# A change to a kernel

A Trainium2 kernel in Tile. Each change is traced through the code before it is run; then its result is given, and at the end why.

## The inputs

From the reference program:

~~~python
D_MODEL = 1024
BATCH = 1
SEQ = 256
DEPTH = 2
MIX_WIDTH = D_MODEL
ATTN_WIDTH = MIX_WIDTH // 2
HGRN_WIDTH = MIX_WIDTH - ATTN_WIDTH
HEAD_DIM = 64
N_ATTN_HEADS = ATTN_WIDTH // HEAD_DIM
HGRN_EXPAND = 64
N_HGRN_HEADS = HGRN_WIDTH // HGRN_EXPAND
HGRN_VDIM = HGRN_WIDTH // N_HGRN_HEADS
DILATED_PATTERNS = ((128, 1), (512, 4), (2048, 16))
ATTN_BLOCK = 128
HGRN_CHUNK = 64
ROPE_THETA = 10000.0
N_EXPERTS = 16
N_GROUPS = 4
EXPERTS_PER_GROUP = N_EXPERTS // N_GROUPS
TOP_K = 2
D_FF_EXPERT = 512
RMS_EPS = 1e-6
IN_COLS = 3 * ATTN_WIDTH + 4 * HGRN_WIDTH
kernel_name = 'hybrid_dilated_attn_hgrn2_grouped_moe_adaln'
_drawn_inputs = setup_inputs
def setup_inputs(seed: int = 0) -> dict:
    key = jax.random.key(seed)
    ks = jax.random.split(key, 16)
    D, E, F = D_MODEL, N_EXPERTS, D_FF_EXPERT
    offsets = jax.random.randint(ks[2], (BATCH, 1), 0, 1024, dtype=jnp.int32)
    positions = (offsets + jnp.arange(SEQ, dtype=jnp.int32)[None, :]).astype(jnp.int32)
    return {
        'x': jax.random.normal(ks[0], (BATCH, SEQ, D), jnp.float32),
        'c': jax.random.normal(ks[1], (BATCH, D), jnp.float32),
        'positions': positions,
        'w_in': jax.random.normal(ks[3], (DEPTH, D, IN_COLS), jnp.float32) * D ** -0.5,
        'w_out': jax.random.normal(ks[4], (DEPTH, MIX_WIDTH, D), jnp.float32) * MIX_WIDTH ** -0.5,
        'attn_norm': 1.0 + 0.05 * jax.random.normal(ks[5], (DEPTH, ATTN_WIDTH), jnp.float32),
        'hgrn_norm': 1.0 + 0.05 * jax.random.normal(ks[6], (DEPTH, HGRN_WIDTH), jnp.float32),
        'lb_params': 0.5 * jax.random.normal(ks[7], (DEPTH, HGRN_WIDTH), jnp.float32),
        'ada_w': jax.random.normal(ks[8], (DEPTH, D, 6 * D), jnp.float32) * (0.5 * D ** -0.5),
        'ada_b': 0.02 * jax.random.normal(ks[9], (DEPTH, 6 * D), jnp.float32),
        'w_router': jax.random.normal(ks[10], (D, E), jnp.float32) * D ** -0.5,
        'b_router': 0.01 * jax.random.normal(ks[11], (E,), jnp.float32),
        'w_gate': jax.random.normal(ks[12], (DEPTH, E, D, F), jnp.float32) * D ** -0.5,
        'w_up': jax.random.normal(ks[13], (DEPTH, E, D, F), jnp.float32) * D ** -0.5,
        'w_down': jax.random.normal(ks[14], (DEPTH, E, F, D), jnp.float32) * F ** -0.5,
        'final_norm': 1.0 + 0.05 * jax.random.normal(ks[15], (D,), jnp.float32),
    }
def setup_inputs(seed=0):
    import zlib
    import numpy as np
    out = dict(_drawn_inputs(seed))
    spreads = {}
    factors = {'hgrn_norm': 2.862, 'lb_params': 4.71}
    for name, (base, spread) in spreads.items():
        noise = np.random.default_rng([zlib.crc32(name.encode()), seed]).standard_normal(out[name].shape)
        drawn = base * np.exp(spread * noise) if base else spread * noise
        out[name] = __import__('jax').numpy.asarray(drawn.astype(out[name].dtype))
    for name, factor in factors.items():
        out[name] = (out[name] * factor).astype(out[name].dtype)
    return out
~~~

## The kernel

This version passes the check below. Parts that the changes do not touch are left out, as marked.

~~~python
from contextlib import ExitStack, nullcontext
import concourse.bass as bass
import concourse.tile as tile
from concourse import mybir
from concourse._compat import with_exitstack
from concourse.bass_isa import ReduceOp
F32 = mybir.dt.float32
I32 = mybir.dt.int32
F32R = mybir.dt.float32r
AF = mybir.ActivationFunctionType
ALU = mybir.AluOpType
AX = mybir.AxisListType
P = 128
D = 1024
S = 256
L = 2
NE = 16
FF = 512
EPS = 1e-6
BIG = 1000.0
SHARES = ((96, 32), (96, 32), (96, 32), (64, 64), (64, 64), (64, 64))
NF = 4
NV = NE - NF
GF = NF // 2
MIX_SLOTS = 8
MOE_EXTRA = 7
SPLIT_BUFS = 4
TWO_PI = 6.283185307179586
C_ID = 0
C_ONE = 128
C_INVF = 256
C_INC = 288
C_EARLY = 292
C_BIAS = 292
C_U = 676
C_IOTA = 804
C_LM = 1060
C_LO = 1508
C_LIM = 1524
C_KEY = 1540
C_NUM = 1556
C_CAP = 1572
C_POW = 1588
C_N = 1604
class Ring:
    def __init__(self, tc, pool, nslots):
        self.nc = tc.nc
        self.free = []
        self.extra = set()
        self.bound = 0
        self.gate = 0
        self.specs = []
        self.issued = []
        self.n_issued = 0
        self.count = 0
        self.add(pool, nslots)
    def add(self, pool, n, extra=False):
        for _ in range(n):
            self.lend(pool, f"w{self.count}", extra)
            self.count += 1
    def lend(self, pool, tag, extra=True):
        self.free.append((pool, tag))
        if extra:
            self.extra.add((pool, tag))
    def pump(self):
        while self.n_issued < len(self.specs):
            keys = [k for k in self.free if self.n_issued < self.bound or k not in self.extra]
            if not keys or self.n_issued >= self.gate:
                break
            key = keys[0]
            self.free.remove(key)
            pool, tag = key
            label, width, src = self.specs[self.n_issued]
            t = pool.tile([P, 2048], F32, tag=tag, name=f"{tag}_{self.n_issued}")
            v = t.rearrange("p (a b) -> p a b", b=width)
            self.nc.sync.dma_start(v, src() if callable(src) else src)
            self.issued.append((key, label, v))
            self.n_issued += 1
    def drop_extra(self):
        assert all(k in self.free for k in self.extra)
        self.free = [k for k in self.free if k not in self.extra]
        self.extra = set()
    def take(self, label):
        for i, (key, lab, v) in enumerate(self.issued):
            if lab == label:
                del self.issued[i]
                return key, v
        raise KeyError(label)
    def release(self, key):
        self.free.append(key)
        self.pump()
HF, HQ, AQ, AK, AV, HI, HG = 4, 3, 0, 1, 2, 5, 6
@with_exitstack
def tile_trunk(ctx: ExitStack, tc: tile.TileContext, x, c, positions, w_in, w_out, attn_norm,
# ... lines 95 to 97 left out
    pe, ve, ac, gp = nc.tensor, nc.vector, nc.scalar, nc.gpsimd
    cp = ctx.enter_context(tc.tile_pool(name="cp", bufs=1))
    mp = ctx.enter_context(tc.tile_pool(name="mp", bufs=1))
    wp = ctx.enter_context(tc.tile_pool(name="wp", bufs=1))
    pp = ctx.enter_context(tc.tile_pool(name="pp", bufs=2, space=bass.MemoryType.PSUM))
    ps_n = [0]
    def psum(tag):
        ps_n[0] += 1
        return pp.tile([P, 512], F32, tag=tag, name=f"{tag}_{ps_n[0]}")
    ring = Ring(tc, wp, MIX_SLOTS)
    lp = ctx.enter_context(tc.tile_pool(name="lp", bufs=1))
    def spec8(label, src):
        v = src.rearrange("(p j) f -> p j f", j=8)
        return [(label + (h,), 512, v[:, 4 * h:4 * h + 4, :]) for h in range(2)]
    def spec4(label, src, perm):
        v = src.rearrange(perm, p=P)
        return [(label + (h,), 1024, v[:, 2 * h:2 * h + 2, :]) for h in range(2)]
    def add_ada(l, b):
        ring.specs += spec8(("ada", l, b), ada_w[l, :, b * 512:(b + 1) * 512])
    ORDER = (HF, HQ, AQ, AK, AV, HI, HG)
    ADA_AFTER = {HF: (4,), HQ: (), AQ: (5,), AK: (6,), AV: (7,), HI: (8,), HG: (9,)}
    ROUTES = (("pe",) * 6, ("pe","pe","pe","pe","ve","ve"))
    COL_AFTER = {HF: (), HQ: (), AQ: (0,), AK: (1,), AV: (2,), HI: (3,), HG: ()}
    expert = {}
    def expert_spec(nm, w, l, g, i, h):
        def src():
            if g < GF:
                v = w[l, 2 * g + i]
            else:
                v = w[l, bass.ds(expert[l](g, i), 1)].rearrange("o a b -> (o a) b")
            if nm == "d":
                return v.rearrange("(p j) d -> p j d", j=4)[:, :, 512 * h:512 * h + 512]
            return v.rearrange("(p j) f -> p j f", j=8)[:, 4 * h:4 * h + 4, :]
        return ((nm, l, g, i, h), 512, src)
# ... lines 132 to 155 left out
    cs = cp.tile([P, C_N], F32, name="cs")
    X = cp.tile([P, 2, D], F32, name="X")
    cT = cp.tile([P, 8], F32, name="cT")
    brow = cp.tile([P, 512], F32, name="brow")
    posi = cp.tile([P, 2], I32, name="posi")
    wr = cp.tile([P, 8, NE], F32, name="wr")
    br = cp.tile([P, NE], F32, name="br")
    prow = cp.tile([32, P], F32, name="prow")
    pcol = cp.tile([P, 24], F32, name="pcol")
# ... lines 165 to 167 left out
    ring.gate = 2
# ... lines 169 to 171 left out
    ring.gate = 4
# ... lines 173 to 178 left out
    ring.gate = 8
# ... lines 180 to 184 left out
    ring.gate = gates[0]
    lbp = pcol[:, 0:8].rearrange("p (l g) -> p l g", l=L)
    gains = pcol[:, 8:24].rearrange("p (k l g) -> p k l g", k=2, l=L)
    ident = cs[:, C_ID:C_ID + 128]
    abias = cs[:, C_BIAS:C_BIAS + 384]
    umat = cs[:, C_U:C_U + 128]
    ones = cs[:, C_ONE:C_ONE + 128]
# ... lines 192 to 202 left out
    mhalf = cp.tile([P, 4], F32, name="mhalf")
    gp.memset(mhalf, -0.5)
    cact = cp.tile([P, 8], F32, name="cact")
    cz = cp.tile([P, 8, 32], F32, name="cz")
    gp.memset(cz, 0.0)
    ac.activation(cact, cT, AF.Sigmoid)
    ve.tensor_tensor(cact, cact, cT, op=ALU.mult)
    ve.tensor_copy(cz[:, :, 0], cact)
    lb = cp.tile([P, L, 4], F32, name="lb")
    oml = cp.tile([P, L, 4], F32, name="oml")
    def lower_bounds():
# ... lines 214 to 216 left out
        tmp4 = cp.tile([P, 4], F32, name="tmp4")
        mx4 = cp.tile([P, 4], F32, name="mx4")
# ... lines 219 to 230 left out
    cosf = cp.tile([P, 2, 64], F32, name="cosf")
    sinf = cp.tile([P, 2, 64], F32, name="sinf")
    def rope_tables():
        posf = cp.tile([P, 2], F32, name="posf")
        ang = cp.tile([P, 2, 32], F32, name="ang")
        kk = cp.tile([P, 2, 32], F32, name="kk")
        ve.tensor_copy(posf, posi)
        for tt in range(2):
# ... lines 239 to 241 left out
        ve.tensor_scalar(kk, kk, magic, None, op0=ALU.subtract)
# ... lines 243 to 247 left out
        ac.activation(kk, ang, AF.Sin, scale=0.5)
        ve.tensor_tensor(kk, kk, kk, op=ALU.mult)
# ... lines 250 to 252 left out
    mcol = cp.tile([P, 4, 8], F32, name="mcol")
    modB = {}
    ssum = cp.tile([P, 4], F32, name="ssum")
    rstd = cp.tile([P, 4], F32, name="rstd")
    def rsqrt_of(dst, src, n):
        gp.tensor_scalar(dst, src, 1.0 / n, EPS, op0=ALU.mult, op1=ALU.add)
        return gp.tensor_tensor(dst, dst, mhalf[:, :dst.shape[1]], op=ALU.pow)
    def ada_rows(l, b, tag):
        ps = psum(tag)
        for r in range(2):
            key, w = ring.take(("ada", l, b, r))
            for t in range(4):
                pe.matmul(ps[32 * t:32 * t + 32, :], cz[:, r * 4 + t, :], w[:, t, :], start=(r == 0), stop=(r == 1),
                          tile_position=(0, 32 * t))
            ring.release(key)
        acc = mp.tile([P, 512], F32, tag="acc", name=f"acc{l}_{b}")
        k = l * 12 + b
        ve.scalar_tensor_tensor(acc, brow, ident[:, k:k + 1], ps, op0=ALU.mult, op1=ALU.add)
        return acc
    def ada_init(l, b, tag, eng):
        acc = mp.tile([P, 512], F32, tag=tag, name=f"{tag}{l}_{b}")
        k = l * 12 + b
        eng.tensor_scalar(acc, brow, ident[:, k:k + 1], None, op0=ALU.mult)
        return acc
    def ada_rows_ve(l, b, out):
        acc = ada_init(l, b, "accn", ve)
        for r in range(2):
            key, w = ring.take(("ada", l, b, r))
            for t in range(4):
                j = r * 4 + t
                ve.scalar_tensor_tensor(acc, w[:, t, :], cact[:, j:j + 1], acc, op0=ALU.mult, op1=ALU.add)
                if t == 3:
                    ring.release(key)
                yield
        out.append(acc)
    def ada_rows_ap(l, b, out):
        acc = ada_init(l, b, "acc", gp)
        for r in range(2):
            key, w = ring.take(("ada", l, b, r))
            for t in range(4):
                j = r * 4 + t
                ac.activation(w[:, t, :], w[:, t, :], AF.Copy, scale=cact[:, j:j + 1])
                gp.tensor_tensor(acc, acc, w[:, t, :], op=ALU.add)
                if t == 3:
                    ring.release(key)
                yield
        out.append(acc)
    def ada_col(b, acc, tag):
        pst = psum(tag)
        w, half = {0: 0, 1: 1, 3: 2, 4: 3}[b // 2], b % 2
        av = acc.rearrange("k (m e) -> k m e", e=8)
        hs = slice(64 * half, 64 * half + 64)
        for j in range(8):
            pe.matmul(pst[hs, j:j + 1], av[:, :, j], ones[:, 0:1], start=True, stop=True,
                      tile_position=(0, 64 * half))
        ve.tensor_copy(mcol[hs, w, :], pst[hs, 0:8])
    def ada_cols(l):
        prev = None
        for b in range(4):
            acc = ada_rows(l, b, "at")
            if prev is not None:
                ada_col(*prev, "mm")
            prev = (b, acc)
        ada_col(*prev, "mm")
    def ada_block(l, b, route, spread):
        w, half = b // 2 - 2, b % 2
        if half == 0:
            if w == 1:
                pair = mp.tile([P, 2, D], F32, tag="mod12", name=f"mod12_{l}")
                modB[1], modB[2] = pair[:, 0, :], pair[:, 1, :]
            elif w != 2:
                modB[w] = mp.tile([P, D], F32, tag="mod0", name=f"mod{w}_{l}")
        if route == "pe":
            acc = ada_rows(l, b, "at")
            yield
        else:
            box = []
            yield from (ada_rows_ap if route == "ap" else ada_rows_ve)(l, b, box)
            acc = box[0]
        dst = modB[w][:, half * 512:(half + 1) * 512]
        if spread == "pe":
            ps = psum("at")
            pe.matmul(ps, ones, acc, start=True, stop=True)
            ac.activation(dst, ps, AF.Copy)
        else:
            gp.partition_all_reduce(dst, acc, P, ReduceOp.add)
        if w in (1, 2):
            ada_col(b, acc, "at")
        yield
    nrm = cp.tile([P, 2], F32, name="nrm")
    nsum = cp.tile([P, 2, 2], F32, name="nsum")
    def square_half(tt, hf):
        junk = mp.tile([P, 512], F32, tag="acc", name="junk")
        ac.activation(junk, X[:, tt, hf * 512:(hf + 1) * 512], AF.Square, accum_out=nsum[:, tt, hf:hf + 1])
    def norm_scale():
        ve.tensor_reduce(nrm, nsum, axis=AX.X, op=ALU.add)
        return rsqrt_of(nrm, nrm, D)
    def norm_all():
        for tt in range(2):
            for hf in range(2):
                square_half(tt, hf)
        return norm_scale()
    def rms_stat(junk, tt):
        ac.activation(junk, X[:, tt, :], AF.Square, accum_out=ssum[:, tt:tt + 1])
        rsqrt_of(rstd[:, tt:tt + 1], ssum[:, tt:tt + 1], D)
    halves = ((0, 64, 0), (64, 128, 1))
    def mixing(l, sp, carry, scaled):
        xh = mp.tile([P, 2, D], F32, tag="h", name=f"xh{l}")
        pss = [psum(t) for t in ("tr", "tr", "hg", "hg")]
        for tt in range(2):
# ... lines 363 to 370 left out
        F = sp.tile([P, 4, S], F32, tag="F", name="F")
        K = sp.tile([P, 4, S], F32, tag="K", name="K")
        Q = sp.tile([P, 4, 2, S], F32, tag="Q", name="Q")
        VG = mp.tile([P, 2048], F32, tag="h", name=f"VG{l}")
        Vh = VG[:, 0:1024].rearrange("p (t e) -> p t e", t=2)
        G = VG[:, 1024:2048].rearrange("p (g t) -> p g t", g=4)
        V = sp.tile([P, 2, 512], F32, tag="V", name="V")
        QT = sp.tile([P, 4, 2, S], F32, tag="QT", name="QT")
        KT = sp.tile([P, 4, S], F32, tag="KT", name="KT")
        ST0 = sp.tile([P, 8, S], F32, tag="ST0", name="ST0")
        ST1 = sp.tile([P, 8, P], F32, tag="ST1", name="ST1")
# ... lines 382 to 390 left out
        held = {}
        n_split = [0]
        def split_next():
# ... lines 394 to 397 left out
            lab, j, c0, last = pieces[i]
            if lab not in held:
                held[lab] = ring.take(lab)
            key, wt = held[lab]
            src = wt[:, j, c0:c0 + 512]
            hi = lp.tile([P, 512], F32R, tag="whi", bufs=SPLIT_BUFS, name="whi")
            lo = lp.tile([P, 512], F32R, tag="wlo", bufs=SPLIT_BUFS, name="wlo")
            ac.activation(hi, src, AF.Copy)
            (gp if i % 3 == 2 and 3 < i < 56 else ve).tensor_tensor(lo, src, hi.bitcast(F32), op=ALU.subtract)
            splits.append((hi, lo))
            if last:
                ring.release(key)
        def next_split(ahead=True):
            if not splits:
                split_next()
            r = splits.pop(0)
            if ahead:
                split_next()
            return r
        for _ in range(SPLIT_BUFS - 1):
            split_next()
        hH = lp.tile([P, 8, S], F32R, tag="hH", name="hH")
        hL = lp.tile([P, 8, S], F32R, tag="hL", name="hL")
        for j in range(8):
            ps = pss[j // 2][:, (j % 2) * 256:(j % 2) * 256 + 256]
            sc_, sh_ = mcol[:, 1, j:j + 1], mcol[:, 0, j:j + 1]
            t_ = lp.tile([P, S], F32, tag="rt1", bufs=2, name="t32")
            ac.activation(hH[:, j, :], ps, AF.Identity, scale=sc_, bias=sh_)
            ve.scalar_tensor_tensor(t_, ps, sc_, hH[:, j, :].bitcast(F32), op0=ALU.mult, op1=ALU.subtract)
            ve.tensor_scalar(hL[:, j, :], t_, sh_, None, op0=ALU.add)
        def mm3(ps, aH, aL, bH, bL, first, last):
            pe.matmul(ps, aH, bH, start=first, stop=False)
            pe.matmul(ps, aH, bL, start=False, stop=False)
            pe.matmul(ps, aL, bH, start=False, stop=last)
        def chan_major():
            pss = [psum("mm"), psum("mm")]
            for j in range(8):
                hi, lo = next_split()
                for cg in range(4):
                    cc = slice(cg * 128, (cg + 1) * 128)
                    o = pss[cg // 2][:, (cg % 2) * 256:(cg % 2) * 256 + 256]
                    mm3(o, hi[:, cc], lo[:, cc], hH[:, j, :], hL[:, j, :], j == 0 and cg % 2 == 0, j == 7 and cg % 2 == 1)
                if j < 7:
                    yield None
            yield [ps.rearrange("p (i t) -> p i t", i=2) for ps in pss]
        def tok_major():
            pss = [psum("mm"), psum("mm")]
            for j in range(8):
                hi, lo = next_split()
                for tt in range(2):
                    tk = slice(tt * 128, (tt + 1) * 128)
                    mm3(pss[tt], hH[:, j, tk], hL[:, j, tk], hi, lo, j == 0, j == 7)
                if j < 7:
                    yield None
            yield pss
        def rotary_store(pss, which):
            raws = []
            for tt in range(2):
                t1 = lp.tile([P, 8, 64], F32, tag="rt1", bufs=2, name="rt1")
                ac.activation(t1, pss[tt].rearrange("p (h e) -> p h e", e=64), AF.Copy)
                raws.append(t1)
            for tt in range(2):
                t1 = raws[tt]
                t2 = sp.tile([P, 8, 64], F32, tag="rt2", bufs=2, name="rt2")
# ... lines 462 to 512 left out
        def rotaries():
            for which in range(2):
                while len(state.get("rot", ())) <= which:
                    yield
                for _ in state["rot"][which]:
                    yield
            state["qk"] = True
        def hgrn_scores():
# ... lines 521 to 536 left out
            for lv in range(7):
                h = 1 << lv
                nb = 64 // h
                ntot = sp.tile([P, 4, S // (2 * h)], F32, tag=f"tot{lv}", name=f"tot{lv}") if lv < 6 else None
# ... lines 541 to 574 left out
        AT = sp.tile([P, 4, S], F32, tag="AT", name="AT")
        rng = ((0, 128), (128, 384))
        def attention():
# ... lines 578 to 581 left out
            def finish(hh, sc, po):
                cg, hd = hh // 2, hh % 2
                pt = psum("tr")
                for i in range(3):
                    pe.transpose(pt[:, i * 128:(i + 1) * 128], sc[:, i * 128:(i + 1) * 128], ident)
                et = sp.tile([P, 384], F32, tag="et", bufs=2, name="et")
                ac.activation(et, pt[:, 0:384], AF.Copy)
                yield
                hs = slice(cg * 128 + hd * 64, cg * 128 + hd * 64 + 64)
                o = po[hd * 64:hd * 64 + 64, 0:256]
                pe.matmul(o, V[:, 0, hs], et[:, 0:256], start=True, stop=False, tile_position=(0, hd * 64))
                pe.matmul(o[:, 128:256], V[:, 1, hs], et[:, 256:384], start=False, stop=True,
                          tile_position=(0, hd * 64))
                if hd == 1:
                    ac.activation(AT[:, cg, :], po[:, 0:256], AF.Copy)
            for hh in range(9):
                if hh < 8:
# ... lines 599 to 602 left out
                    sc = sp.tile([P, 384], F32, tag="sc", bufs=2, name="sc")
                    mx = sp.tile([P, 2], F32, tag="mx", bufs=2, name="mx")
                    dn = sp.tile([P, 2], F32, tag="dn", bufs=2, name="dn")
# ... lines 606 to 625 left out
        def stats(sq, k):
            st = psum("tr")
            for tt in range(2):
                for cg in range(4):
                    pe.matmul(st[:, tt:tt + 1], sq[:, cg, tt * 128:(tt + 1) * 128], ones[:, 0:1], start=(cg == 0),
                              stop=(cg == 3))
            ve.tensor_copy(ssum[:, k:k + 2], st[:, 0:2])
            rsqrt_of(rstd[:, k:k + 2], ssum[:, k:k + 2], 512)
        def hgrn_out():
            while "vh" not in state or "tree" not in state:
                yield
            M32 = state["M32"] = sp.tile([P, 4, S], F32, tag="Q", name="M32")
            sqR = sp.tile([P, 4, S], F32, tag="K", name="sqR")
# ... lines 639 to 651 left out
        def ada_rest():
            for i, b in enumerate(ORDER):
                for a in ADA_AFTER[b]:
                    while n_split[0] < 8 * i + 8:
                        yield
                    yield from ada_block(l, a, ROUTES[l][a - 4], "gp")
        def ada_next():
            for i, b in enumerate(ORDER):
                for a in COL_AFTER[b]:
                    while n_split[0] < 8 * i + 8:
                        yield
                    box = []
                    yield from ada_rows_ve(l + 1, a, box)
                    ada_col(a, box[0], "at")
                    yield
        def run(gens):
            gens = list(gens)
            while gens:
                gens = [g for g in gens if next(g, gens) is not gens]
# ... lines 671 to 674 left out
        for i, _ in enumerate(inproj()):
# ... lines 676 to 678 left out
                next(gens[2], None)
            next(ada, None)
        run(gens)
        tiny = sp.tile([P, 1], F32, tag="mx", bufs=2, name="tiny")
        with tc.issue_after(state["exp"].ins):
            ac.activation(tiny, ones[:, 0:1], AF.Sigmoid)
            for cgp, ps in enumerate(state["G"]):
                sig = ac.activation(G[:, 2 * cgp:2 * cgp + 2, :], ps, AF.Sigmoid)
        MH = lp.tile([P, 8, S], F32R, tag="hH", name="MH")
        ML = lp.tile([P, 8, S], F32R, tag="hL", name="ML")
# ... lines 689 to 692 left out
        sqA = sp.tile([P, 4, S], F32, tag="F", name="sqA")
# ... lines 694 to 696 left out
        for c in range(0, 4, 2):
            cc = slice(4 + c, 6 + c)
            ve.tensor_tensor(M32[:, c:c + 2, :], M32[:, c:c + 2, :], G[:, c:c + 2, :], op=ALU.mult)
            ac.activation(MH[:, cc, :], M32[:, c:c + 2, :], AF.Copy)
            ve.tensor_tensor(ML[:, cc, :], M32[:, c:c + 2, :], MH[:, cc, :].bitcast(F32), op=ALU.subtract)
        stats(sqA, 0)
        run([ada])
        carry.update(MH=MH, ML=ML, mm3=mm3, next_split=next_split)
    def out_proj(l, MH, ML, mm3, next_split):
        def add_x(ps, tt, hf, k, eng):
            ds_ = slice(hf * 512, (hf + 1) * 512)
            u = lp.tile([P, 512], F32, tag="rt1", bufs=2, name="u")
            ve.scalar_tensor_tensor(u, ps, rstd[:, k:k + 1], modB[0][:, ds_], op0=ALU.mult, op1=ALU.mult)
            eng.tensor_tensor(X[:, tt, ds_], X[:, tt, ds_], u, op=ALU.add)
        pss = [psum(t) for t in ("mm", "mm", "at", "at")]
        for cg in range(4):
            for hf in range(2):
                hi, lo = next_split()
                for tt in range(2):
                    tk = slice(tt * 128, (tt + 1) * 128)
                    mm3(pss[tt * 2 + hf], MH[:, cg, tk], ML[:, cg, tk], hi, lo, cg == 0, cg == 3)
        for tt in range(2):
            for hf in range(2):
                add_x(pss[tt * 2 + hf], tt, hf, tt, gp)
        for hf in range(2):
            ws = [next_split(False) for cg in range(4)]
            pss = [psum("mm") for tt in range(2)]
            for tt in range(2):
                tk = slice(tt * 128, (tt + 1) * 128)
                for cg, (hi, lo) in enumerate(ws):
                    mm3(pss[tt], MH[:, 4 + cg, tk], ML[:, 4 + cg, tk], hi, lo, cg == 0, cg == 3)
                add_x(pss[tt], tt, hf, 2 + tt, ve)
    def router_weights(sp):
        wrs = sp.tile([P, 8, NE], F32, tag="wrs", name="wrs")
        wrt = sp.tile([P, 8, NE], F32, tag="wrt", name="wrt")
        lcon = sp.tile([P, NE], F32, tag="lcon", name="lcon")
        ve.tensor_tensor(wrs, wr, mcol[:, 3, :, None].to_broadcast([P, 8, NE]), op=ALU.mult)
        ve.tensor_tensor(wrt, wr, mcol[:, 2, :, None].to_broadcast([P, 8, NE]), op=ALU.mult)
        ve.tensor_reduce(lcon, wrt.rearrange("p j e -> p e j"), axis=AX.X, op=ALU.add)
        ps = psum("tr")
        pe.matmul(ps[:, 0:NE], ones, lcon, start=True, stop=True)
        ve.tensor_tensor(lcon, ps[:, 0:NE], br, op=ALU.add)
        return wrs, lcon
    def norm2(l, xT, wrs):
        h2 = mp.tile([P, 2, D], F32, tag="h", name=f"h2{l}")
        lg = psum("hg")
        for tt in range(2):
            tk = slice(tt * 128, (tt + 1) * 128)
            for jq in range(2):
                ps = psum("tr")
                for i in range(4):
                    pe.transpose(ps[:, i * 128:(i + 1) * 128], X[:, tt, 4 * jq + i::8], ident)
                (ac.copy if jq else ve.tensor_copy)(xT[:, 4 * jq:4 * jq + 4, tk], ps.rearrange("p (i t) -> p i t", i=4))
            for j in range(8):
                done = pe.matmul(lg[:, tt * NE:(tt + 1) * NE], xT[:, j, tk], wrs[:, j, :], start=(j == 0), stop=(j == 7))
            rms_stat(h2[:, tt, :], tt)
        for tt in range(2):
            ve.scalar_tensor_tensor(h2[:, tt, :], X[:, tt, :], rstd[:, tt:tt + 1], modB[2], op0=ALU.mult,
                                    op1=ALU.mult)
            gp.tensor_tensor(h2[:, tt, :], h2[:, tt, :], modB[1], op=ALU.add)
        return h2, lg, done
    def router(lg, lcon, sp):
        def t(shape, name):
            return sp.tile([P] + shape, F32, tag=name, name=name)
        e = t([8, 4], "e")
        ef = e.rearrange("p (t g) i -> p t (g i)", t=2)
        m2 = t([2, 1], "m2")
        for tt in range(2):
            ve.scalar_tensor_tensor(ef[:, tt, :], lg[:, tt * NE:(tt + 1) * NE], rstd[:, tt:tt + 1], lcon, op0=ALU.mult,
                                    op1=ALU.add)
        ve.tensor_reduce(m2[:, :, 0], ef, axis=AX.X, op=ALU.max)
        ve.tensor_tensor(ef, ef, m2.to_broadcast([P, 2, 16]), op=ALU.subtract)
        ac.activation(e, e, AF.Exp)
        ve.tensor_reduce(m2[:, :, 0], ef, axis=AX.X, op=ALU.add)
        ve.reciprocal(m2, m2)
        ve.tensor_tensor(ef, ef, m2.to_broadcast([P, 2, 16]), op=ALU.mult)
        def ahead(v, n, nm, limit):
            a4, b4 = t([n, 4, 4], nm + "a"), t([n, 4, 4], nm + "b")
            r = t([n, 4], nm + "r")
            vj = v[:, :, None, :].to_broadcast([P, n, 4, 4])
            vi = v[:, :, :, None].to_broadcast([P, n, 4, 4])
            ve.tensor_tensor(a4, vj, vi, op=ALU.is_ge)
            ve.tensor_tensor(a4, a4, lo4[:, None].to_broadcast([P, n, 4, 4]), op=ALU.mult)
            ve.tensor_tensor(b4, a4, a4.rearrange("p n i j -> p n j i"), op=ALU.subtract)
            ve.tensor_reduce(r, b4, axis=AX.X, op=ALU.add)
            ve.tensor_tensor(r, r, limit[:, None, :].to_broadcast([P, n, 4]), op=ALU.is_lt)
            return r
        cw = t([8, 4], "cw")
        sel = ahead(e, 8, "q", lim2)
        ve.tensor_tensor(cw, e, sel, op=ALU.mult)
        gs = t([8], "gs")
        ve.tensor_reduce(gs, cw, axis=AX.X, op=ALU.add)
        gsel = ahead(gs.rearrange("p (t g) -> p t g", t=2), 2, "g", lim1).rearrange("p t g -> p (t g)")[:, :, None]
        ve.tensor_tensor(sel, sel, gsel.to_broadcast([P, 8, 4]), op=ALU.mult)
        rk = t([2, 16], "rk")
# ... lines 792 to 798 left out
        ve.tensor_tensor(gr, gr, gsel, op=ALU.mult)
        ve.tensor_tensor(cw, cw, gr.to_broadcast([P, 8, 4]), op=ALU.mult)
        ve.scalar_tensor_tensor(rk, sf, -BIG, pk[:, 0:32].rearrange("p (t e) -> p t e", t=2), op0=ALU.mult,
                                op1=ALU.add)
        cwf = cw.rearrange("p (t g) i -> p t (g i)", t=2)
        def order():
# ... lines 805 to 824 left out
            idi = sp.tile([P, n], I32, tag="idi", name="idi")
# ... lines 826 to 833 left out
        def excess(cnt, oh):
# ... lines 835 to 838 left out
            codei = sp.tile([P, 2], I32, tag="codei", name="codei")
# ... lines 840 to 844 left out
            ve.scalar_tensor_tensor(bits[:, 1, :], cap, 128.0, cnt, op0=ALU.add, op1=ALU.is_lt)
            ve.tensor_tensor(bits, bits, pow2[:, None, :].to_broadcast([P, 2, 16]), op=ALU.mult)
            ve.tensor_reduce(codef, bits, axis=AX.X, op=ALU.add)
            ve.tensor_copy(codei, codef)
            return cap, codei
        return rk, cwf, order, excess
    def moe(l, sp, h2, lg, lcon, done):
        hH = lp.tile([P, 2, D], F32R, tag="hH", name="h2H")
        hL = lp.tile([P, 2, D], F32R, tag="hL", name="h2L")
        rk, cw, order, excess = router(lg, lcon, sp)
        def one_hot(dst, cols, parts, base=0):
            for tt in range(2):
                for (a, b), col in zip(parts, cols):
                    ve.tensor_scalar(dst[:, tt, a:b], iota[:, base:base + b - a], col[:, tt:tt + 1], None,
                                     op0=ALU.is_equal)
        def wide(n, cols, name):
            return [lp.tile([P, 512 // cols, cols], F32, tag="whi", bufs=SPLIT_BUFS, name=name) for _ in range(n)]
        def work(shape, dt, name):
            return lp.tile([P] + shape, dt, tag="wlo", bufs=SPLIT_BUFS, name=name)
        def gather_one(Pm):
            hg = wide(2, P, "hg")
            for jb in range(2):
                ps = psum("tr")
                for jj in range(4):
                    for tt in range(2):
                        pe.matmul(ps[:, jj * 128:(jj + 1) * 128], h2[:, tt, jb * 4 + jj::8], Pm[:, tt, :].bitcast(F32),
                                  start=(tt == 0), stop=(tt == 1))
                (ac.copy if jb else ve.tensor_copy)(hg[jb], ps.rearrange("p (j s) -> p j s", j=4))
            return [hg[j // 4][:, j % 4, :] for j in range(8)]
# ... lines 874 to 886 left out
        def slots(Pm, wcols, parts):
            Pf = Pm.bitcast(F32)
            sc = lp.tile([P, S], F32R, tag="rt1", bufs=2, name="scat")
            cws = sp.tile([P, 1], F32, tag="cws", bufs=2, name="cws")
# ... lines 891 to 900 left out
        def tiles(parts):
            r = []
            for i, (a, b) in enumerate(parts):
                while a < b:
                    n = next(n for n in (128, 64, 32) if a % n == 0 and a + n <= b)
                    r.append((i, a, n))
                    a += n
            return r
        def mm_tiles(ps, lhs, ws, ts_, first, last):
            for i, a, n in ts_:
                pe.matmul(ps[a:a + n, :], lhs[:, a:a + n], ws[i], start=first, stop=last,
                          tile_position=(0, a) if n < 128 else None)
        def proj(ps, hg, w, ts_):
            for j in range(8):
                mm_tiles(ps, hg[j], [w[j // 4][i][:, j % 4, :] for i in range(len(w[0]))], ts_, j == 0, j == 7)
        def gate(hg, wg, ts_):
            pg = psum("mm")
            proj(pg, hg, wg, ts_)
            a = work([FF], F32, "a")
            ac.activation(a, pg, AF.Silu)
            return a
        def up(hg, wu, a, ts_, fill=None):
            pu = psum("mm")
            proj(pu, hg, wu, ts_)
            ve.tensor_tensor(a, a, pu, op=ALU.mult)
            if fill:
                fill()
            pt = psum("tr")
            for jj in range(4):
                pe.transpose(pt[:, jj * 128:(jj + 1) * 128], a[:, jj::4], ident)
            aT = work([4, P], F32, "aT")
            ac.activation(aT, pt.rearrange("p (j s) -> p j s", j=4), AF.Copy)
            return aT
        def down(aT, wd, ts_, hf):
            ps = psum("hg")
            for jj in range(4):
                mm_tiles(ps, aT[:, jj, :], [w[:, jj, :] for w in wd[hf]], ts_, jj == 0, jj == 3)
            return ps
        def weigh(yy, ps, cws, hf):
            u = mp.tile([P, 512], F32, tag="accn", name="u")
            ve.scalar_tensor_tensor(u, ps, cws, modB[3][:, hf * 512:(hf + 1) * 512], op0=ALU.mult, op1=ALU.mult)
            ac.activation(yy[:, 0, :], u, AF.Copy)
            ve.tensor_tensor(yy[:, 1, :], u, yy[:, 0, :].bitcast(F32), op=ALU.subtract)
        def scatter(yy, sc, hf, tt):
            ds_ = slice(hf * 512, (hf + 1) * 512)
            ps = psum("at")
            for i in range(2):
                pe.matmul(ps, sc[:, tt * 128:(tt + 1) * 128], yy[:, i, :], start=(i == 0), stop=(i == 1))
            ve.tensor_tensor(X[:, tt, ds_], X[:, tt, ds_], ps, op=ALU.add)
        def take4(nm, g):
            r = [[ring.take((nm, l, g, i, h)) for i in range(2)] for h in range(2)]
            return [k for row in r for k, _ in row], [[v for _, v in row] for row in r]
# ... lines 953 to 962 left out
        def number(g, i):
            k = NV - 1 - (g - GF) if i else g - GF
            if k not in loaded:
                loaded[k] = nc.sync.value_load(idi[0:1, k:k + 1], min_val=NF, max_val=15)
            return loaded[k]
        expert[l] = number
        ring.gate = gates[l + 1] if l + 1 < L else len(ring.specs)
        ring.pump()
        for q, (n, _) in enumerate(SHARES):
            cols[q + GF] = ([rp[:, :, k] for k in (q, NV - 1 - q)], [wp_[:, :, k] for k in (q, NV - 1 - q)],
                            ((0, n), (n, 128)))
        for tt in range(2):
            ac.activation(hH[:, tt, :], h2[:, tt, :], AF.Copy)
            gp.tensor_tensor(hL[:, tt, :], h2[:, tt, :], hH[:, tt, :].bitcast(F32), op=ALU.subtract)
        with tc.issue_after(marks[0].ins), tc.issue_after(marks[1].ins):
            for b in (10, 11):
                for _ in ada_block(l, b, "pe", "pe"):
                    pass
        sl = {0: slots(Pm0, cols[0][1], even)}
        cap, codei = excess(cnt, oh)
        prev = None
        for g in range(8):
# ... lines 985 to 990 left out
            aT = up(hgs.pop(g), wu, a0, ts_, prev)
            for k in ku:
                ring.release(k)
            if g == 0:
                Pm = work([2, P], F32R, "Pm1")
                one_hot(Pm, cols[1][0], cols[1][2])
                hgs[1] = gather_one(Pm)
# ... lines 998 to 1007 left out
            yy = mp.tile([P, 2, 2, 512], F32R, tag="h", name="yy")
            sc, cws = sl.pop(g)
            for hf in range(2):
                weigh(yy[:, hf], down(aT, wd, ts_, hf), cws, hf)
                for k in kd[2 * hf:2 * hf + 2]:
                    ring.release(k)
            def fin(yy, sc, last=False):
                for hf in range(2):
                    for tt in range(2):
                        scatter(yy[:, hf], sc, hf, tt)
                        if last:
                            square_half(tt, hf)
            prev = (lambda yy, sc: lambda last=False: fin(yy, sc, last))(yy, sc)
        prev(True)
        scaled = norm_scale()
        code = [nc.values_load(codei[0:1, i:i + 1], min_val=0, max_val=65535) for i in range(2)]
        whole = ((0, 128),)
        with tc.If(code[0] > 0):
            ve.tensor_tensor(rk, rk, cap[:, None, :].to_broadcast([P, 2, 16]), op=ALU.subtract)
            for e in range(NE):
                with tc.If(((code[0] >> e) & 1) > 0):
                    ws = {}
                    for nm, w in (("g", w_gate), ("u", w_up), ("d", w_down)):
# ... lines 1031 to 1033 left out
                        for h in range(2):
                            t_ = sp.tile([P, 2048], F32, tag=ring_tags[len(ws) * 2 - 2 + h], name="wx")
# ... lines 1036 to 1039 left out
                    def more(p):
                        Px = work([2, P], F32R, "Px")
                        one_hot(Px, [rk[:, :, e]], whole, p * 128)
                        hg = wide(2, P, "hgx")
                        for jb in range(2):
                            ps = psum("tr")
                            for jj in range(4):
                                o = ps[:, jj * 128:(jj + 1) * 128]
                                for tt in range(2):
                                    pe.matmul(o, hH[:, tt, jb * 4 + jj::8], Px[:, tt, :], start=(tt == 0), stop=False)
                                    pe.matmul(o, hL[:, tt, jb * 4 + jj::8], Px[:, tt, :], start=False, stop=(tt == 1))
                            ac.copy(hg[jb], ps.rearrange("p (j s) -> p j s", j=4))
                        hg = [hg[j // 4][:, j % 4, :] for j in range(8)]
                        sc_, cws_ = slots(Px, [cw[:, :, e]], whole)
                        ts_ = tiles(whole)
                        aT_ = up(hg, ws["u"], gate(hg, ws["g"], ts_), ts_)
                        for hf in range(2):
                            yy_ = mp.tile([P, 2, 512], F32R, tag="h", name="yyx")
                            weigh(yy_, down(aT_, ws["d"], ts_, hf), cws_, hf)
                            for tt in range(2):
                                scatter(yy_, sc_, hf, tt)
                    more(0)
                    with tc.If(((code[1] >> e) & 1) > 0):
                        more(1)
            norm_all()
        return scaled
    scaled = norm_all()
    for l in range(L):
        carry = {}
        with tc.tile_pool(name=f"mix{l}", bufs=1) as sp:
            mixing(l, sp, carry, scaled)
        with tc.tile_pool(name=f"moe{l}", bufs=1) as sp:
            ring.bound = bounds[l]
            ring_tags = [f"w{ring.count + i}" for i in range(MOE_EXTRA)]
            ring.add(sp, MOE_EXTRA - 1, True)
            ring.pump()
            xT = sp.tile([P, 8, S], F32, tag=ring_tags[-1], name="xT")
            wrs, lcon = router_weights(sp)
            out_proj(l, **carry)
            h2, lg, done = norm2(l, xT, wrs)
            ring.add(sp, 1, True)
            ring.lend(mp, "mod12")
            ring.pump()
            scaled = moe(l, sp, h2, lg, lcon, done)
            ring.drop_extra()
    xo = mp.tile([P, 2, D], F32, tag="h", name="xo")
    fn = mp.tile([P, D], F32, tag="mod0", name="fn")
    ac.dma_start(fn, final_norm[None, :].to_broadcast([P, D]))
    ov = out[0].rearrange("(t p) d -> p t d", p=P)
    for tt in range(2):
        for hf in range(2):
            ds_ = slice(hf * 512, (hf + 1) * 512)
            ve.scalar_tensor_tensor(xo[:, tt, ds_], X[:, tt, ds_], nrm[:, tt:tt + 1], fn[:, ds_], op0=ALU.mult,
                                    op1=ALU.mult)
            (ac if hf else nc.sync).dma_start(ov[:, tt, ds_], xo[:, tt, ds_])
def _caps():
    caps = [64] * 16
    for q, pair in enumerate(SHARES):
        caps[NF + q], caps[NE - 1 - q] = pair
    return caps
def _constants():
# ... lines 1101 to 1104 left out
    def bias(q, k):
        d = q - k
        n = ((d >= 0) & (d <= 128)).astype(int) + ((d >= 0) & (d % 4 == 0)) + ((d >= 0) & (d % 16 == 0))
        return np.where(n > 0, 8.0 * np.log(np.maximum(n, 1)), -1e30)
# ... lines 1109 to 1131 left out
_INS = ['x', 'c', 'positions', 'w_in', 'w_out', 'attn_norm', 'hgrn_norm', 'lb_params', 'ada_w', 'ada_b',
        'w_router', 'b_router', 'w_gate', 'w_up', 'w_down', 'final_norm']
_OUTS = [((1, 256, 1024), 'float32')]
def kernel(**inputs):
# ... lines 1136 to 1144 left out
    for name, a in named:
        arrays[f"in_{name}_dram"] = a
        args.append(nc.dram_tensor(f"in_{name}_dram", a.shape, _mybir.dt.from_np(a.dtype), kind="ExternalInput").ap())
    for i, (shape, dtype) in enumerate(_OUTS):
        dt = _mybir.dt.from_np(_np.dtype(dtype))
        args.append(nc.dram_tensor(f"out_{i}_dram", shape, dt, kind="ExternalOutput").ap())
# ... lines 1151 to 1156 left out
~~~

## The check

Each version is built for the chip and then run in the instruction-level simulator with its race detector on. The run must end, and the outputs must be finite and agree with the reference within bounds. A version can fail by a data race, a semaphore race, a deadlock, NaN or inf, wrong values, a read of memory that it has not written, or a refusal by the build. The simulator fills memory that was never written with NaN and refuses most reads of bytes that still belong to an earlier tile. Tile gives a tile its slot at its first write; tiles of one tag take their slots in the order in which the code first writes them, while other ready work may be reordered; a deadlock over slots is found when the kernel is built.

## Change 1, to the kernel above

~~~diff
--- before.py
+++ after.py
@@ -257,7 +257,7 @@
     def rsqrt_of(dst, src, n):
         gp.tensor_scalar(dst, src, 1.0 / n, EPS, op0=ALU.mult, op1=ALU.add)
         return gp.tensor_tensor(dst, dst, mhalf[:, :dst.shape[1]], op=ALU.pow)
-    def ada_rows(l, b, tag):
+    def ada_rows(l, b, tag, bare=False):
         ps = psum(tag)
         for r in range(2):
             key, w = ring.take(("ada", l, b, r))
@@ -267,7 +267,10 @@
             ring.release(key)
         acc = mp.tile([P, 512], F32, tag="acc", name=f"acc{l}_{b}")
         k = l * 12 + b
-        ve.scalar_tensor_tensor(acc, brow, ident[:, k:k + 1], ps, op0=ALU.mult, op1=ALU.add)
+        if bare:
+            ac.activation(acc, ps, AF.Copy)
+        else:
+            ve.scalar_tensor_tensor(acc, brow, ident[:, k:k + 1], ps, op0=ALU.mult, op1=ALU.add)
         return acc
     def ada_init(l, b, tag, eng):
         acc = mp.tile([P, 512], F32, tag=tag, name=f"{tag}{l}_{b}")
@@ -323,7 +326,7 @@
             elif w != 2:
                 modB[w] = mp.tile([P, D], F32, tag="mod0", name=f"mod{w}_{l}")
         if route == "pe":
-            acc = ada_rows(l, b, "at")
+            acc = ada_rows(l, b, "at", w == 3)
             yield
         else:
             box = []
@@ -332,7 +335,9 @@
         dst = modB[w][:, half * 512:(half + 1) * 512]
         if spread == "pe":
             ps = psum("at")
-            pe.matmul(ps, ones, acc, start=True, stop=True)
+            k = l * 12 + b
+            pe.matmul(ps, ident[:, k:k + 1].to_broadcast([P, P]), brow, start=True, stop=False)
+            pe.matmul(ps, ones, acc, start=False, stop=True)
             ac.activation(dst, ps, AF.Copy)
         else:
             gp.partition_all_reduce(dst, acc, P, ReduceOp.add)
@@ -340,6 +345,7 @@
             ada_col(b, acc, "at")
         yield
     nrm = cp.tile([P, 2], F32, name="nrm")
+    tiny = cp.tile([P, 1], F32, name="tiny")
     nsum = cp.tile([P, 2, 2], F32, name="nsum")
     def square_half(tt, hf):
         junk = mp.tile([P, 512], F32, tag="acc", name="junk")
@@ -402,8 +408,8 @@
             src = wt[:, j, c0:c0 + 512]
             hi = lp.tile([P, 512], F32R, tag="whi", bufs=SPLIT_BUFS, name="whi")
             lo = lp.tile([P, 512], F32R, tag="wlo", bufs=SPLIT_BUFS, name="wlo")
-            ac.activation(hi, src, AF.Copy)
-            (gp if i % 3 == 2 and 3 < i < 56 else ve).tensor_tensor(lo, src, hi.bitcast(F32), op=ALU.subtract)
+            held["hi"] = ac.activation(hi, src, AF.Copy)
+            (gp if i % 3 == 2 and 3 < i < 56 or i == 63 else ve).tensor_tensor(lo, src, hi.bitcast(F32), op=ALU.subtract)
             splits.append((hi, lo))
             if last:
                 ring.release(key)
@@ -679,7 +685,6 @@
                 next(gens[2], None)
             next(ada, None)
         run(gens)
-        tiny = sp.tile([P, 1], F32, tag="mx", bufs=2, name="tiny")
         with tc.issue_after(state["exp"].ins):
             ac.activation(tiny, ones[:, 0:1], AF.Sigmoid)
             for cgp, ps in enumerate(state["G"]):
@@ -701,8 +706,10 @@
             ve.tensor_tensor(ML[:, cc, :], M32[:, c:c + 2, :], MH[:, cc, :].bitcast(F32), op=ALU.subtract)
         stats(sqA, 0)
         run([ada])
-        carry.update(MH=MH, ML=ML, mm3=mm3, next_split=next_split)
-    def out_proj(l, MH, ML, mm3, next_split):
+        carry.update(MH=MH, ML=ML, mm3=mm3, next_split=next_split, held=held)
+    ADD_ENG = ((ve, ve), (gp, ve))
+    XM_ENG = ((gp, gp), (ve, ve))
+    def out_proj(l, h2, MH, ML, mm3, next_split, held):
         def add_x(ps, tt, hf, k, eng):
             ds_ = slice(hf * 512, (hf + 1) * 512)
             u = lp.tile([P, 512], F32, tag="rt1", bufs=2, name="u")
@@ -725,7 +732,13 @@
                 tk = slice(tt * 128, (tt + 1) * 128)
                 for cg, (hi, lo) in enumerate(ws):
                     mm3(pss[tt], MH[:, 4 + cg, tk], ML[:, 4 + cg, tk], hi, lo, cg == 0, cg == 3)
-                add_x(pss[tt], tt, hf, 2 + tt, ve)
+                add_x(pss[tt], tt, hf, 2 + tt, ADD_ENG[hf][tt])
+                square_half(tt, hf)
+            for tt in range(2):
+                ds_ = slice(hf * 512, (hf + 1) * 512)
+                XM_ENG[hf][tt].tensor_tensor(h2[:, tt, ds_], X[:, tt, ds_], modB[2][:, ds_], op=ALU.mult)
+        with tc.issue_after(held["hi"].ins):
+            ac.activation(tiny, ones[:, 0:1], AF.Exp)
     def router_weights(sp):
         wrs = sp.tile([P, 8, NE], F32, tag="wrs", name="wrs")
         wrt = sp.tile([P, 8, NE], F32, tag="wrt", name="wrt")
@@ -737,8 +750,7 @@
         pe.matmul(ps[:, 0:NE], ones, lcon, start=True, stop=True)
         ve.tensor_tensor(lcon, ps[:, 0:NE], br, op=ALU.add)
         return wrs, lcon
-    def norm2(l, xT, wrs):
-        h2 = mp.tile([P, 2, D], F32, tag="h", name=f"h2{l}")
+    def norm2(l, h2, xT, wrs):
         lg = psum("hg")
         for tt in range(2):
             tk = slice(tt * 128, (tt + 1) * 128)
@@ -747,14 +759,15 @@
                 for i in range(4):
                     pe.transpose(ps[:, i * 128:(i + 1) * 128], X[:, tt, 4 * jq + i::8], ident)
                 (ac.copy if jq else ve.tensor_copy)(xT[:, 4 * jq:4 * jq + 4, tk], ps.rearrange("p (i t) -> p i t", i=4))
+        norm_scale()
+        for tt in range(2):
+            tk = slice(tt * 128, (tt + 1) * 128)
             for j in range(8):
                 done = pe.matmul(lg[:, tt * NE:(tt + 1) * NE], xT[:, j, tk], wrs[:, j, :], start=(j == 0), stop=(j == 7))
-            rms_stat(h2[:, tt, :], tt)
-        for tt in range(2):
-            ve.scalar_tensor_tensor(h2[:, tt, :], X[:, tt, :], rstd[:, tt:tt + 1], modB[2], op0=ALU.mult,
-                                    op1=ALU.mult)
-            gp.tensor_tensor(h2[:, tt, :], h2[:, tt, :], modB[1], op=ALU.add)
-        return h2, lg, done
+        ve.scalar_tensor_tensor(h2[:, 0, :], h2[:, 0, :], nrm[:, 0:1], modB[1], op0=ALU.mult, op1=ALU.add)
+        ac.activation(h2[:, 1, :], h2[:, 1, :], AF.Copy, scale=nrm[:, 1:2])
+        gp.tensor_tensor(h2[:, 1, :], h2[:, 1, :], modB[1], op=ALU.add)
+        return lg, done
     def router(lg, lcon, sp):
         def t(shape, name):
             return sp.tile([P] + shape, F32, tag=name, name=name)
@@ -762,11 +775,13 @@
         ef = e.rearrange("p (t g) i -> p t (g i)", t=2)
         m2 = t([2, 1], "m2")
         for tt in range(2):
-            ve.scalar_tensor_tensor(ef[:, tt, :], lg[:, tt * NE:(tt + 1) * NE], rstd[:, tt:tt + 1], lcon, op0=ALU.mult,
+            ve.scalar_tensor_tensor(ef[:, tt, :], lg[:, tt * NE:(tt + 1) * NE], nrm[:, tt:tt + 1], lcon, op0=ALU.mult,
                                     op1=ALU.add)
         ve.tensor_reduce(m2[:, :, 0], ef, axis=AX.X, op=ALU.max)
         ve.tensor_tensor(ef, ef, m2.to_broadcast([P, 2, 16]), op=ALU.subtract)
-        ac.activation(e, e, AF.Exp)
+        ex = ac.activation(e, e, AF.Exp)
+        with tc.issue_after(ex.ins):
+            ac.activation(tiny, ones[:, 0:1], AF.Silu)
         ve.tensor_reduce(m2[:, :, 0], ef, axis=AX.X, op=ALU.add)
         ve.reciprocal(m2, m2)
         ve.tensor_tensor(ef, ef, m2.to_broadcast([P, 2, 16]), op=ALU.mult)
@@ -847,11 +862,11 @@
             ve.tensor_reduce(codef, bits, axis=AX.X, op=ALU.add)
             ve.tensor_copy(codei, codef)
             return cap, codei
-        return rk, cwf, order, excess
+        return rk, cwf, order, excess, ex
     def moe(l, sp, h2, lg, lcon, done):
         hH = lp.tile([P, 2, D], F32R, tag="hH", name="h2H")
         hL = lp.tile([P, 2, D], F32R, tag="hL", name="h2L")
-        rk, cw, order, excess = router(lg, lcon, sp)
+        rk, cw, order, excess, ex = router(lg, lcon, sp)
         def one_hot(dst, cols, parts, base=0):
             for tt in range(2):
                 for (a, b), col in zip(parts, cols):
@@ -972,7 +987,8 @@
             cols[q + GF] = ([rp[:, :, k] for k in (q, NV - 1 - q)], [wp_[:, :, k] for k in (q, NV - 1 - q)],
                             ((0, n), (n, 128)))
         for tt in range(2):
-            ac.activation(hH[:, tt, :], h2[:, tt, :], AF.Copy)
+            with tc.issue_after(ex.ins):
+                ac.activation(hH[:, tt, :], h2[:, tt, :], AF.Copy)
             gp.tensor_tensor(hL[:, tt, :], h2[:, tt, :], hH[:, tt, :].bitcast(F32), op=ALU.subtract)
         with tc.issue_after(marks[0].ins), tc.issue_after(marks[1].ins):
             for b in (10, 11):
@@ -991,6 +1007,11 @@
             aT = up(hgs.pop(g), wu, a0, ts_, prev)
             for k in ku:
                 ring.release(k)
+            if g == 7 and l == L - 1:
+                (_, ft), (_, xt) = [k for k in ring.free if k not in ring.extra][:2]
+                fn = wp.tile([P, 2048], F32, tag=ft, name="fn")[:, 0:D]
+                xo = wp.tile([P, 2048], F32, tag=xt, name="xo").rearrange("p (t d) -> p t d", t=2)
+                nc.sync.dma_start(fn, final_norm[None, :].to_broadcast([P, D]))
             if g == 0:
                 Pm = work([2, P], F32R, "Pm1")
                 one_hot(Pm, cols[1][0], cols[1][2])
@@ -1020,6 +1041,15 @@
             prev = (lambda yy, sc: lambda last=False: fin(yy, sc, last))(yy, sc)
         prev(True)
         scaled = norm_scale()
+        def finish():
+            for hf in range(2):
+                for tt in range(2):
+                    ds_ = slice(hf * 512, (hf + 1) * 512)
+                    (ve if tt else gp).tensor_tensor(xo[:, tt, ds_], X[:, tt, ds_], fn[:, ds_], op=ALU.mult)
+        if l == L - 1:
+            finish()
+        else:
+            xo = None
         code = [nc.values_load(codei[0:1, i:i + 1], min_val=0, max_val=65535) for i in range(2)]
         whole = ((0, 128),)
         with tc.If(code[0] > 0):
@@ -1062,7 +1092,9 @@
                     with tc.If(((code[1] >> e) & 1) > 0):
                         more(1)
             norm_all()
-        return scaled
+            if l == L - 1:
+                finish()
+        return scaled, xo
     scaled = norm_all()
     for l in range(L):
         carry = {}
@@ -1075,23 +1107,23 @@
             ring.pump()
             xT = sp.tile([P, 8, S], F32, tag=ring_tags[-1], name="xT")
             wrs, lcon = router_weights(sp)
-            out_proj(l, **carry)
-            h2, lg, done = norm2(l, xT, wrs)
+            h2 = mp.tile([P, 2, D], F32, tag="h", name=f"h2{l}")
+            out_proj(l, h2, **carry)
+            lg, done = norm2(l, h2, xT, wrs)
             ring.add(sp, 1, True)
             ring.lend(mp, "mod12")
             ring.pump()
-            scaled = moe(l, sp, h2, lg, lcon, done)
+            scaled, xo = moe(l, sp, h2, lg, lcon, done)
             ring.drop_extra()
-    xo = mp.tile([P, 2, D], F32, tag="h", name="xo")
-    fn = mp.tile([P, D], F32, tag="mod0", name="fn")
-    ac.dma_start(fn, final_norm[None, :].to_broadcast([P, D]))
     ov = out[0].rearrange("(t p) d -> p t d", p=P)
-    for tt in range(2):
-        for hf in range(2):
+    for hf in range(2):
+        for tt in range(2):
             ds_ = slice(hf * 512, (hf + 1) * 512)
-            ve.scalar_tensor_tensor(xo[:, tt, ds_], X[:, tt, ds_], nrm[:, tt:tt + 1], fn[:, ds_], op0=ALU.mult,
-                                    op1=ALU.mult)
-            (ac if hf else nc.sync).dma_start(ov[:, tt, ds_], xo[:, tt, ds_])
+            if tt:
+                ve.tensor_scalar(xo[:, tt, ds_], xo[:, tt, ds_], nrm[:, tt:tt + 1], None, op0=ALU.mult)
+            else:
+                ac.activation(xo[:, tt, ds_], xo[:, tt, ds_], AF.Copy, scale=nrm[:, tt:tt + 1])
+            (ac if tt else nc.sync).dma_start(ov[:, tt, ds_], xo[:, tt, ds_])
 def _caps():
     caps = [64] * 16
     for q, pair in enumerate(SHARES):
~~~

### Trace

1. Hunks in order.
- `ada_rows` gains `bare`: for it, `acc` (mp tag "acc") is a ScalarE copy of PSUM, without the `brow` term.
- `ada_block` passes `w == 3`; the "pe" spread gains a matmul of an `ident` column broadcast against `brow`, then `ones` with `acc`, in one bank of tag "at".
- `tiny` moves from the mix pool (tag "mx") to `cp`.
- The split stores `held["hi"]`; piece 63 subtracts on gp.
- `carry` gains `held`. `out_proj` gains `h2`, `square_half`, the multiply by `modB[2]`, and an Exp into `tiny`.
- `norm2` uses `nrm` in place of `rstd`. `router` uses `nrm`, puts a Silu into `tiny`, and returns `ex`.
- The `hH` copies are issued after `ex`.
- At g == 7 of the last layer, `fn` and `xo` take two free ring tags of `wp`.
- `finish` multiplies X by `fn`; the tail scales `xo` by `nrm` and stores it.

2. Is the bias lost or doubled anywhere? `w = b // 2 - 2` gives 3 only for b = 10 and 11, and those blocks are called only in `moe`, as `ada_block(l, b, "pe", "pe")`. `ada_rest` covers 4 to 9 with spread "gp", so w is 0, 1 or 2 and `bare` is False there. `ada_cols` leaves the default. Every `bare` block therefore meets the new bias matmul, and no other block does.

3. Value of the spread. The stationary operand is [128,128] with each column equal to `ident[:, k]`; out[m, n] is the sum over p of ident[p,k]·brow[p,n], which is brow[k, n]. For l=0, b=10, k is 10; for l=1, b=11, k is 23, inside the identity. The second matmul adds the column sum of `acc`. The old total is the same. Could rows of `brow` beyond 23 be NaN? The loads are left out, but every other block still runs `scalar_tensor_tensor(acc, brow, ident[:, k:k + 1], ps, ...)` over all 128 partitions and sums the result, so a NaN there would already reach `modB[0]`. Finite rows times zero add nothing.

4. PSUM rules for it. The first matmul has `start=True, stop=False` over the whole 2 KiB bank, the second `start=False`, both on all 128 partitions. The PSUM page of the Trainium skill states that a flagged first matmul overwrites and a later one adds where the bit is set, so the sum is right. Both write one tile, so the tracker keeps their order. The operands are both fp32 in SBUF, with 512 columns, and a zero step lies in a free dim only.

5. Slots for blocks 10 and 11. First writes under "at" (two slots): rows-10, spread-10, rows-11, spread-11. rows-11 needs rows-10 freed by the `ac` copy into acc10. acc11 (one slot) needs acc10 freed by the `ones` matmul into spread-10. spread-11 needs the `ac` copy of spread-10. Each need points to earlier code. The added NoSync edges toward `marks` also point back, whichever engine those are on; how `marks` is set is left out.

6. `tiny`: three writes per layer, all on `ac`, and no reader; its input `ones` is a constant column. Its old slot in "mx" vanishes with no reader. Growth is one small column in `cp`.

7. `held["hi"]`: can it collide with a label? Labels tested by `lab not in held` come from specs built as tuples such as `label + (h,)`, so a string key is distinct from them. The piece count is 7·8 = 56 plus 16 for `out_proj` (4·2, then 2·4), so i runs to 71 and piece 63 exists. `gp if (i % 3 == 2 and 3 < i < 56) or i == 63 else ve` parses as intended; both operands are SBUF. At the end of `out_proj` all 72 are split and `held["hi"]` is the last one's activation, earlier than the Exp.

8. Is X final when it is squared? The attention adds cover all four (tt, hf) before the second loop. In that loop, trip hf=0, tt=0: `add_x(pss[0], 0, 0, 2, ve)`, then `square_half(0, 0)` on X[:, 0, 0:512], which gets no later add before `moe`. Trip hf=1, tt=0 adds on gp and then squares columns 512 to 1023. The four cells of `nsum` are each written once before `norm_scale()` reads them. `junk` takes tag "acc" after all mixing blocks were drained by `run([ada])`.

9. `h2`: allocated before `out_proj`, first written by `XM_ENG[hf][tt].tensor_tensor(h2[:, tt, ds_], ...)`. The slot of "h" held `VG`; its last reads, of `G` and `Vh`, are in `mixing`, earlier in the code. All four quarters of `h2` are written: (hf, tt) = 00, 01, 10, 11. `modB[2]` is complete by `run([ada])`; `mod12` is lent only after `norm2`, and a ring tile there waits for the readers' release.

10. `norm2` arithmetic: X·modB[2]·nrm + modB[1], as before apart from the order of multiplication. Row 0 uses one in-place `scalar_tensor_tensor` with the same pattern in and out; row 1 is a ScalarE Copy with a [P,1] scale, then a gp add in SBUF. The ScalarE page says a scale may be a per-partition pointer operand, so the form is legal.

11. Does anything still need `rstd[:, 0:2]` from `rms_stat`? `add_x` reads the values from `stats`, written in mixing. `router` now reads `nrm`, rewritten by `norm_scale()` and not again until after the g loop. `h2` already carries the scale, so the printed gathers need none. Parts of `router` and `slots` are left out; no printed line of `moe` reads `rstd`.

12. The logits bank: tt=0 accumulates eight steps, then tt=1 starts in the same bank on columns 16 to 31. Its start clears bits after the first group has ended, and nothing is added to columns 0 to 15 afterward. `done` is still the last matmul. xT is wholly written before; transposes rotate over two "tr" banks with earlier copies freeing them.

13. `router` returns five values and the call unpacks five. The edge from the `hH` copies to `ex` points to earlier code, and `ex` needs lg, lcon and nrm, never hH.

14. Are there two free base slots at g == 7? Slots in the last layer's `moe`: 8 base, 6 + 1 from `sp`, 1 lent, so 16. One group has 12 tiles. After `ku` is released the down tiles hold 4. Even if the gate tiles (their release is in unseen lines) still held 4, 8 would be free in all, but the base ones might then be fewer. The gate matmuls precede `up`, and `a0` is already made, so a release before this point is the natural reading. With 4 held, at least 4 base keys are free. Base keys are all `wp`, matching `wp.tile(..., tag=ft)`.

15. Can the ring take those tags again? At l=1 `ring.gate` is `len(ring.specs)` and g=7's down tiles are the last specs; a later `pump` finds nothing to issue. The previous tiles of those tags were released after their last matmul in code order, so the first writes of `fn` and `xo` wait only on earlier readers. Size is the same 2048 floats. The overflow path uses `ring_tags` in `sp`, not these.

16. Output path: `finish` follows `prev(True)`, so X is final; if the overflow block runs, X changes, `norm_all()` renews `nrm`, and `finish()` rewrites `xo`. The tail scales each quarter once, in place with equal patterns, then stores it: four of four quarters. `wp` is open until exit. At l=0 `xo = None` and `finish` is never called, so no unbound name is read.

17. Weighing. No step found a fault. The riskiest new access is `xo`/`fn` in recycled ring tags; `keys` freed by `ring.release` after the readers, with no specs left, close it. Second is the broadcast stationary operand, whose sum works out exactly. The forecast is that the version passes, with small doubt over the unseen release of the gate slots and the builder's view of the new operand forms.

Verdict before the run: it passes the check (chance of passing: 88 in 100).

### Result

The version passed the check.

## Why change 1 passed

A near version deadlocked:

~~~text
DeadlockException: Deadlock detected!
Tile wx_11430 (needed by I-11419, BassTileConditionalBlock from kernel.py::1058) is waiting for a slot of tag 'w15' of pool 'moe1' (bufs=1); all of that tag's slots are held by fn_11328.
If the tiles on a line above must be live at the same time, raise bufs= for their tag or give some of them another tag.
  line 1183, in kernel: with _tile.TileContext(nc, schedule_with_timeline_sim=True) as tc:
~~~

From that version to this one:

~~~diff
--- before.py
+++ after.py
@@ -1009,6 +1009,7 @@
                 ring.release(k)
             if g == 7 and l == L - 1:
-                pool, tag = ring.free[0]
-                fn = pool.tile([P, 2048], F32, tag=tag, name="fn")[:, 0:D]
+                (_, ft), (_, xt) = [k for k in ring.free if k not in ring.extra][:2]
+                fn = wp.tile([P, 2048], F32, tag=ft, name="fn")[:, 0:D]
+                xo = wp.tile([P, 2048], F32, tag=xt, name="xo").rearrange("p (t d) -> p t d", t=2)
                 nc.sync.dma_start(fn, final_norm[None, :].to_broadcast([P, D]))
             if g == 0:
@@ -1047,5 +1048,4 @@
                     (ve if tt else gp).tensor_tensor(xo[:, tt, ds_], X[:, tt, ds_], fn[:, ds_], op=ALU.mult)
         if l == L - 1:
-            xo = mp.tile([P, 2, D], F32, tag="h", name="xo")
             finish()
         else:
~~~

The place most easily broken is the slot for `fn` and `xo`, which both stay live until after the overflow block: `finish()` inside `tc.If(code[0] > 0)` reads `fn` again, and the tail reads `xo`. Inside that block the spare experts allocate `wx` tiles from `sp` with `tag=ring_tags[...]`. A slot named there must be free by then.

The near version took `ring.free[0]`, whatever its pool. Slot names count up: eight base slots w0 to w7, seven for layer 0 (w8 to w14), so `w15` is `ring_tags[0]` of `moe1`. The message shows `fn` holding `w15` while a `wx` tile needed by a conditional block waits for it. `fn` is released only after a read that comes later, in the enclosing `tc.If(code[0] > 0)`, so neither can move.

The line that prevents it is `[k for k in ring.free if k not in ring.extra][:2]` with `wp.tile`: base tags are never in `ring_tags`. No later ring tile contends either: in the last layer `ring.gate` is `len(ring.specs)`, and `pump` gives any free base key to a waiting spec, so base keys still free after it mean that every spec has been issued.

The second hunk removes `xo` from tag "h" of `mp`. The block's `yyx` tiles use that tag, so a long-lived `xo` there would likely have blocked them too; the message names only `fn`, and that case was not run alone.

The deciding rule, that a tile waits while its tag's slots are held, comes from the message.

On a chip. No chip run of this version is shown, and a pass in the simulator leaves that open.

The trace in hindsight. The forecast was right. Step 15 decided it: "The overflow path uses `ring_tags` in `sp`, not these" is the fact the near version violated, and the missing specs close the other way in. One detail of step 3 is false: not every other block runs that `scalar_tensor_tensor`, because the blocks that go through `ada_rows_ve` start from the `tensor_scalar` of `ada_init`. Its conclusion stands, since both forms multiply all 128 partitions of `brow`. Recounts hold: 16 slots, 12 tiles per group, 72 pieces, at least 4 free base keys with 4 held. Step 16 did not mention that `yyx` uses tag "h", though `xo` no longer sits there.

Step 14 rested on left-out lines for the gate tiles' release, step 15 on the left-out order of the specs, and step 7 on the partly left-out `split_next`. The pass settles that two base keys were free at g == 7, that the build accepts the broadcast stationary operand, and that the simulator runs it.

To carry over. When a tile that lives to the end of the kernel borrows a slot from a recycling pool, check that no later conditional block allocates under the same tag while that tile is still to be read.
